# A change to a kernel

A Trainium2 kernel in Tile. Each change is traced through the code before it is run; then its result is given, and at the end why.

## The inputs

From the reference program:

~~~python
D_MODEL = 1024
BATCH = 1
SEQ = 512
DEPTH = 2
DEC_BATCH = 8
DEC_SEQ = 4
PAST_LEN = 1024
PAGE_SIZE = 128
WINDOW = 128
SWA_BLOCK = WINDOW
HD_A = 64
HQ_A = 8
HKV_A = 2
G_A = HQ_A // HKV_A
H_B = 4
DK_B = 64
DV_B = 128
GATE_RANK = 16
GATE_TAU = 16.0
GLA_CHUNK = 64
CONV_W = 3
D_FF = ((8 * D_MODEL // 3 + 127) // 128) * 128
N_EVEN = (DEPTH + 1) // 2
N_ODD = DEPTH // 2
EPS = 1e-6
SPLIT_EVEN = (HQ_A * HD_A, HKV_A * HD_A, HKV_A * HD_A, H_B * DK_B, H_B * DK_B, H_B * DV_B, H_B * DV_B, GATE_RANK)
D_IN_EVEN = sum(SPLIT_EVEN)
D_MIX_EVEN = HQ_A * HD_A + H_B * DV_B
kernel_name = "hybrid_swa_gla_shortconv_convffn_step"
_drawn_inputs = setup_inputs
def setup_inputs(seed: int = 0) -> dict:
    key = jax.random.key(seed)
    ks = jax.random.split(key, 24)
    f32 = jnp.float32
    D = D_MODEL
    F2 = 2 * D_FF
    def nrm(k, shape, scale):
        return jax.random.normal(k, shape, f32) * scale
    return {
        "x_prompt": nrm(ks[0], (BATCH, SEQ, D), 1.0),
        "x_sample": nrm(ks[1], (DEC_BATCH, DEC_SEQ, D), 1.0),
        "cache_swa_k": nrm(ks[2], (N_EVEN, DEC_BATCH, WINDOW, HKV_A, HD_A), 1.0),
        "cache_swa_v": nrm(ks[3], (N_EVEN, DEC_BATCH, WINDOW, HKV_A, HD_A), 1.0),
        "state_gla": nrm(ks[4], (N_EVEN, DEC_BATCH, H_B, DK_B, DV_B), 0.5),
        "state_conv": nrm(ks[5], (N_ODD, DEC_BATCH, CONV_W - 1, D), 1.0),
        "state_ffn": nrm(ks[6], (DEPTH, DEC_BATCH, CONV_W - 1, F2), 1.0),
        "norm_mix_pre": 1.0 + nrm(ks[7], (DEPTH, D), 0.05),
        "norm_mix_post": 1.0 + nrm(ks[8], (DEPTH, D), 0.05),
        "norm_ffn_pre": 1.0 + nrm(ks[9], (DEPTH, D), 0.05),
        "norm_ffn_post": 1.0 + nrm(ks[10], (DEPTH, D), 0.05),
        "w_in_even": nrm(ks[11], (N_EVEN, D, D_IN_EVEN), D ** -0.5),
        "w_gate_up": nrm(ks[12], (N_EVEN, GATE_RANK, H_B * DK_B), GATE_RANK ** -0.5),
        "b_gate": nrm(ks[13], (N_EVEN, H_B * DK_B), 0.1),
        "attn_sinks": nrm(ks[14], (N_EVEN, HQ_A), 0.5),
        "gla_norm": 1.0 + nrm(ks[15], (N_EVEN, H_B * DV_B), 0.05),
        "w_out_even": nrm(ks[16], (N_EVEN, D_MIX_EVEN, D), D_MIX_EVEN ** -0.5),
        "w_in_odd": nrm(ks[17], (N_ODD, D, 3 * D), D ** -0.5),
        "conv_w_odd": nrm(ks[18], (N_ODD, CONV_W, D), CONV_W ** -0.5),
        "w_out_odd": nrm(ks[19], (N_ODD, D, D), D ** -0.5),
        "ffn_up": nrm(ks[20], (DEPTH, D, F2), D ** -0.5),
        "ffn_conv_w": nrm(ks[21], (DEPTH, CONV_W, F2), CONV_W ** -0.5),
        "ffn_conv_b": nrm(ks[22], (DEPTH, F2), 0.02),
        "ffn_down": nrm(ks[23], (DEPTH, D_FF, D), D_FF ** -0.5),
    }
def setup_inputs(seed=0):
    import zlib
    import numpy as np
    out = dict(_drawn_inputs(seed))
    spreads = {}
    factors = {}
    for name, (base, spread) in spreads.items():
        noise = np.random.default_rng([zlib.crc32(name.encode()), seed]).standard_normal(out[name].shape)
        drawn = base * np.exp(spread * noise) if base else spread * noise
        out[name] = __import__('jax').numpy.asarray(drawn.astype(out[name].dtype))
    for name, factor in factors.items():
        out[name] = (out[name] * factor).astype(out[name].dtype)
    return out
~~~

## The kernel

This version passes the check below. Parts that the changes do not touch are left out, as marked.

~~~python
from contextlib import ExitStack
import numpy as np
import concourse.bacc as _bacc
import concourse.bass as bass
import concourse.tile as tile
from concourse import mybir
from concourse._compat import with_exitstack
from concourse.bass_utils import run_bass_kernel_spmd as _run
from concourse.masks import make_identity
F32 = mybir.dt.float32
F32R = mybir.dt.float32r
U32 = mybir.dt.uint32
# ... lines 13 to 15 left out
P = 128
D = 1024
NC = D // P
TP = 512
NB, NT = 8, 4
TS = NB * NT
T = TP + TS
HALF = ((0, 256), (256, 288))
W = 128
HD = 64
# ... lines 26 to 32 stand in the diff
AW = 568
SLOPES = [2.0 ** (-(i + 1)) for i in range(8)]
QA, KA, VA, QB, KB, VB, RB, GLR = 0, 512, 640, 768, 1024, 1280, 1792, 2304
def _constants():
# ... lines 37 to 40 left out
    ndist = np.where(ok, -dist, 2.0 * NEG).astype(np.float32)
    rows = np.arange(P)
    n4, h, t = rows // 32, (rows // 4) % 8, rows % 4
    sl = np.array(SLOPES)[h]
    dbias = np.full((P, 2, P + TS), NEG, np.float32)
# ... lines 46 to 52 left out
    hsel = (h[:, None] == np.arange(8)[None, :]).astype(np.float32)
# ... lines 54 to 69 left out
CA_N = 256 + 2 * (P + TS) + 16
CB_N = 10 * P + 32 * 2 + 8
# ... lines 72 to 111 left out
    conv_s,
    ffn_s,
):
# ... lines 115 to 124 stand in the diff
    uid = [0]
    def nm(s):
        uid[0] += 1
        return f"{s}{uid[0]}"
    def at(dt=F32, w=T, s="a"):
        return apool.tile([P, w], dt, tag="a", name=nm(s))
# ... lines 131 to 137 stand in the diff
        return hpool.tile([P, 288], F32, tag="h", name=nm("h"))
    def vt_(n, s="v"):
        return vpool.tile([P, n], F32, tag="v", name=nm(s))
    def bc_mid(ap2, n):
        return ap2.unsqueeze(1).to_broadcast([ap2.shape[0], n, ap2.shape[1]])
    ident = cpool.tile([P, P], F32, tag="ident", name="ident")
    make_identity(nc, ident)
    ones = cpool.tile([P, 1], F32, tag="ones", name="ones")
    V.memset(ones, 1.0)
    warm = cpool.tile([P, 1], F32, tag="warm", name="warm")
    S.activation(warm, ones, AF.Square)
    mhalf = cpool.tile([P, 8], F32, tag="mhalf", name="mhalf")
    V.memset(mhalf, -0.5)
# ... lines 151 to 200 stand in the diff
            ins.ins,
            first.ins.name,
            mybir.DependencyInfo(mybir.DependencyClass.NoSync, mybir.DependencyReason.DATA),
            reason="issue order",
        )
# ... lines 206 to 235 stand in the diff
        return [[(j, 0), (j, 1)] for j in range(j0, j0 + n)]
    def load_rows(parts):
        n = sum(r for _, r in parts)
        rows = tt(w=P, s="rows")
        k = 0
        for src, r in parts:
            nc.scalar.dma_start(rows[k : k + r, :], src)
            k += r
        return rows, n
    def to_cols(dst, rows, n):
        ps = pst()
        transpose(ps[:, :n], rows[:n, :])
        S.activation(dst, ps[:, :n], AF.Copy)
    def rstd_half(ss, bc, hf, lag=None):
        ps = pst()
        t0, n = HALF[hf]
        starts = (0, 128) if hf == 0 else (256, 384, T - P)
        k = len(starts)
        for i, s0 in enumerate(starts):
            ins = PE.matmul(ps[:, i : i + 1], lhsT=ss[:, s0 : s0 + P], rhs=ones, start=True, stop=True)
# ... lines 256 to 259 left out
        root = G.tensor_tensor(r[:, :k], r[:, :k], mhalf[:, :k], ALU.pow)
        pb = ps[:, 16 : 16 + n]
        for i, s0 in enumerate(starts):
            lhs = r[:, i : i + 1].to_broadcast([P, P])
            if i == 2:
                ins = PE.matmul(pb[:, 256:288], lhsT=lhs, rhs=ident[:, 96:128], start=True, stop=True)
            else:
                ins = PE.matmul(pb[:, i * P : (i + 1) * P], lhsT=lhs, rhs=ident, start=True, stop=True)
        if lag:
            fence(ins, lag[1])
        S.activation(bc[:, t0 : t0 + n], pb, AF.Copy)
# ... lines 271 to 335 stand in the diff
    def new_x():
        return [at(F32R, s="xh") for _ in range(NC)], [at(F32R, s="xl") for _ in range(NC)]
    def split(h, lo, src, sl, g=None):
        if g is None:
            S.activation(h, src, AF.Copy)
            V.tensor_tensor(lo, src, h.bitcast(F32), ALU.subtract)
        else:
            S.activation(h, src, AF.Copy, scale=g)
            V.scalar_tensor_tensor(lo, src, g, h.bitcast(F32), ALU.mult, ALU.subtract)
    def accum_sq(ss, src, c, sl, after=None):
        if c == 0:
            S.activation(ss[:, sl], src, AF.Square)
        else:
            q = ht()
            n = sl.stop - sl.start
            S.activation(q[:, :n], src, AF.Square)
            ins = (V if c == NC - 1 else G).tensor_tensor(ss[:, sl], ss[:, sl], q[:, :n], ALU.add)
            if after is not None and c < NC - 1:
                behind(ins, after)
    xh, xl = new_x()
    bc = at(s="bc")
    def x_chunk(c):
        xt = xts[c // 2]
        for hf in range(2):
            t0, n = HALF[hf]
# ... lines 361 to 367 stand in the diff
            split(xh[c][:, sl], xl[c][:, sl], ps[:, :n], sl, gcol(0, 0, c))
            V.tensor_copy(xres[c][:, sl], ps[:, :n])
    LAG_X = ((0.5, 2.0), (1.5, 3.0))
    xss = at(s="ss")
    def x_hook(kb):
        if kb == 0:
            x_chunk(0)
        for hf in range(2):
            t0, n = HALF[hf]
            accum_sq(xss, xres[kb][:, t0 : t0 + n], kb, slice(t0, t0 + n))
        if kb + 1 < NC:
            x_chunk(kb + 1)
# ... lines 380 to 393 left out
    class Post:
# ... lines 395 to 400 left out
        def ev(self, m, first=True, last=True):
            def f(hf, ps):
                t0, n = HALF[hf]
                sl = slice(t0, t0 + n)
                if first:
                    S.activation(self.m[m][:, sl], ps[:, :n], AF.Copy)
                else:
                    V.tensor_tensor(self.m[m][:, sl], self.m[m][:, sl], ps[:, :n], ALU.add)
                if last:
                    src = ps[:, :n] if first else self.m[m][:, sl]
                    self.square(self.cnt[hf], src, hf, sl)
                    self.collect(m, hf, sl)
                    self.cnt[hf] += 1
                    if self.cnt[hf] == NC:
                        self.finish(hf)
            return f
        def square(self, m, src, hf, sl):
            accum_sq(self.ss, src, m, sl)
        def collect(self, m, hf, sl):
            pass
        def finish(self, hf):
            root = rstd_half(self.ss, self.bc, hf, (3.0, 4.4) if hf == 0 else (5.0, 7.0))
            if hf == 0:
# ... lines 424 to 430 stand in the diff
                lo()
            self.next_norm(0, root)
            vhold[:] = [self.apply(1)]
            self.next_norm(1)
        def apply(self, hf):
            t0, n = HALF[hf]
            sl = slice(t0, t0 + n)
            self.later = []
            order = []
            def chain(ins):
                if order:
# ... lines 442 to 446 left out
            def add(c):
                x = xres[c][:, sl]
                chain(V.tensor_tensor(x, x, self.m[c][:, sl], ALU.add))
                if self.nk is not None:
                    S.activation(self.xh[c][:, sl], x, AF.Copy, scale=gcol(self.nk, self.nl, c))
            def low(c):
# ... lines 453 to 455 left out
                h, lo = self.xh[c][:, sl].bitcast(F32), self.xl[c][:, sl]
# ... lines 457 to 469 left out
        def next_norm(self, hf, after=None):
# ... lines 471 to 478 left out
    class Final(Post):
# ... lines 480 to 542 left out
        def finish(self, hf):
# ... lines 544 to 548 left out
            ps = pg.tile([P, 512], F32, tag="pg", name=nm("pt"))
# ... lines 550 to 554 left out
            step = V.tensor_scalar(r[:, :3], ps[:, :3], 1.0 / D, EPS, ALU.mult, ALU.add)
# ... lines 556 to 563 left out
            for g in range(2):
                for i, t0 in enumerate(self.BLOCKS):
                    y = self.x[i][g]
                    V.scalar_tensor_tensor(y, self.mt[i][g], r[:, i : i + 1], y, ALU.mult, ALU.add)
# ... lines 568 to 570 left out
            V.scalar_tensor_tensor(self.xs, ms[:, :256], r[:, 2:3], self.xs, ALU.mult, ALU.add)
            nc.scalar.dma_start(y_sample.rearrange("n t (q d) -> q (n t) d", q=4), self.xs)
    ALL8 = [[(j, 0)] for j in range(8)] + [[(j, 1)] for j in range(8)]
    LAST8 = seq(4) + [[(j, 0)] for j in range(4, 8)] + [[(j, 1)] for j in range(4, 8)]
    def even_mixer(xh, xl, bc, post):
# ... lines 576 to 597 stand in the diff
            V.tensor_tensor(tmp8, sink, hsel, ALU.mult)
            V.tensor_reduce(srow[:, 0:1], tmp8, AX.X, ALU.add)
            V.tensor_scalar(srow[:, 1:2], srow[:, 0:1], -1.0, None, ALU.mult)
            G.memset(wg[:64, :], 0.0)
# ... lines 602 to 608 stand in the diff
        def ev_to(get, scale=None, rows=P):
            def f(hf, ps):
                sl, n = sl_(hf)
                dst = get()
                if scale is None:
                    V.tensor_tensor(dst[:rows, sl], ps[:rows, :n], bc[:rows, sl], ALU.mult)
                else:
                    V.scalar_tensor_tensor(dst[:rows, sl], ps[:rows, :n], scale, bc[:rows, sl], ALU.mult, ALU.mult)
            return f
        raw = []
        def ev_raw(get, rows=P):
# ... lines 620 to 625 left out
        def ev_list(lst, i, scale=None):
# ... lines 627 to 652 left out
        st = {}
# ... lines 654 to 880 left out
        def head_out(o, m, t0):
# ... lines 882 to 885 left out
            if t0 == TP:
                p6 = pt.rearrange("p (a b i s t) -> p a b i s t", a=2, b=2, i=4, t=NT)
                for h in range(4):
# ... lines 889 to 897 left out
                    split(hh[:, d], hl[:, d], o2[:, s], None)
                return
            for h in range(4):
                hh, hl = ohl(4 + h)
                s = slice(h * m, h * m + m)
                d = slice(t0, t0 + m)
                V.tensor_tensor(o2[:, s], pt[:, s], sr[h][:, d], ALU.mult)
# ... lines 905 to 911 stand in the diff
            ps = pst()
            for hb in range(2):
                if j > 0:
                    PE.matmul(
                        ps[:, hb * 256 : hb * 256 + 256],
                        lhsT=st["qe%d" % hb][:, j * P : j * P + P],
# ... lines 918 to 921 left out
                for par in range(2):
                    h = 2 * hb + par
                    c0 = ((j % 2) * 2 + hb) * P
# ... lines 925 to 932 left out
            pS = pg.tile([P, 512], F32, tag="pg", name=nm("pS"))
            for hb in range(2):
                for par in range(2):
                    h = 2 * hb + par
                    c0 = (j % 2) * 256 + h * 64
# ... lines 938 to 958 left out
        def gla_sample():
            S0 = []
            for hb in range(2):
                for kk in range(2):
                    s0 = at(w=512, s="S0").rearrange("p (n e) -> p n e", n=4)
                    src = state_gla[0, 4 * kk : 4 * kk + 4, 2 * hb : 2 * hb + 2]
                    nc.sync.dma_start(s0, src.rearrange("n h d e -> (h d) n e"))
                    S0.append(s0)
            st["S0"] = S0
            vt, As, kd = st["vt"][4], st["As"], st["kd"][2]
# ... lines 969 to 975 stand in the diff
                G.memset(z[:TS, :], 0.0)
                zv = z[:TS, :].rearrange("p (r n s t) -> p r n s t", r=2, n=NB, t=NT)
                for par in range(2):
                    r = slice(64 * par, 64 * par + 64)
                    G.tensor_copy(
                        qv[r, :, par, :], st["qe%d" % hb][r, TP:T].rearrange("p (n t) -> p n t", t=NT)
                    )
                    c0 = par * 64 + hb * TS
                    G.tensor_copy(zv[:, par, :, par, :], As[:TS, c0 : c0 + TS].rearrange("p (n t) -> p n t", t=NT))
                qz.append(q)
                az.append(z)
            yield
            for a in range(2):
                for hb in range(2):
                    c0 = (2 * a + hb) * P
# ... lines 991 to 1156 left out
        def decode():
            KT = [tt(w=512, s="KT") for _ in range(2)]
            kc, vc = [], []
            for lst, src in ((kc, cache_k), (vc, cache_v)):
                for k in range(2):
                    c = at(w=512, s="kv").rearrange("p (n f) -> p n f", n=4)
                    nc.sync.dma_start(c, src[0, 4 * k : 4 * k + 4].rearrange("n w h d -> w n (h d)"))
                    lst.append(c)
            for k in range(2):
                ps = pst()
# ... lines 1167 to 1173 stand in the diff
                for kv in range(2):
                    r = slice(64 * kv, 64 * kv + 64)
                    G.tensor_copy(qz5[r, :, kv, c, :], qa[c][r, TP:T].rearrange("p (n t) -> p n t", t=4))
            yield
            ps = pst()
            K = P + TS
            for n in range(NB):
                r = slice(32 * (n % 4), 32 * (n % 4) + 32)
                c0 = (n // 4) * K
                ql = qz[:, n * 32 : n * 32 + 32]
# ... lines 1184 to 1188 left out
            s3 = s.rearrange("p (g s) -> p g s", g=2)
# ... lines 1190 to 1231 left out
        kb[0] = at(s="ev")
        jobs = [(8, xh, xl, ev_raw(lambda: kb[0])), (8, xh, xl, ev_raw(lambda: glrT, rows=64), True)]
# ... lines 1234 to 1241 left out
        def tick():
            for g in list(threads):
                if next(g, 1) is not None:
                    threads.remove(g)
        pace = [1.0, 0.0]
        def paced():
            pace[1] += pace[0]
            while pace[1] >= 1.0 - 1e-6:
                pace[1] -= 1.0
                tick()
        def step(n, rate=1.0, hook=None):
            js = jobs[pos[0] : pos[0] + n]
# ... lines 1254 to 1262 stand in the diff
        def gla():
            st["on"] = []
            yield from vtoks()
# ... lines 1266 to 1280 left out
        step(2, hook=x_hook)
        for hf in range(2):
# ... lines 1283 to 1312 left out
        def second():
            paced()
            groups[0] += 1
            if groups[0] >= 2:
                head(5)
            if groups[0] == 8:
                while g in threads:
                    if next(g, 1) is not None:
                        threads.remove(g)
                head(5)
                pace[0] = 0.75
            if groups[0] == 4:
                threads.append(decode())
# ... lines 1326 to 1332 left out
        def third():
# ... lines 1334 to 1339 left out
        run([(4, oh[:4], ol[:4], post.ev(m, False, True)) for m in range(8)], ALL8, tick=third)
    early = {}
    def ffn_rows(l):
        cw = cpool.tile([P, 2, 2 * C2], F32, tag="cw", name=nm("cw"))
        wr = ffn_conv_w[l].rearrange("i (c p) -> (i c) p", p=P)
        br = ffn_conv_b[l : l + 1].rearrange("e (c p) -> (e c) p", p=P)
# ... lines 1346 to 1362 stand in the diff
    def odd_rows():
        stT = cpool.tile([P, NB * 2 * 8], F32, tag="scT", name="scT")
        to_cols(stT, *load_rows([(state_conv[0].rearrange("n i (c p) -> (n i c) p", p=P), P)]))
        early["odd"] = stT
    def ffn(l, xh, xl, bc, post):
        cw, stT = early["ffn", l]
        def cv(i, c):
            return cw[:, i // 2, (i % 2) * C2 + c : (i % 2) * C2 + c + 1]
        stv = stT.rearrange("p (n i c) -> p n i c", n=NB, i=2)
        uc = kpool.tile([P, 18 * C2], F32, tag="k", name=nm("uc"))
        ucv = uc.rearrange("p (g i c) -> p g i c", g=9, i=2)
        us = {}
        gs = {}
        def smp(t):
# ... lines 1377 to 1421 stand in the diff
            c0 += n
            if last:
                out_states(uc, ffn_p[l, 0].rearrange("i (c p) -> (i c) p", p=P),
                           ffn_s[l].rearrange("n i (c p) -> (n i c) p", p=P), 2 * C2)
                if isinstance(post, Final):
# ... lines 1427 to 1433 stand in the diff
        for g in range(0, len(spans), 4):
            ps = pst()
            o = tt(w=512, s="so")
            for i, (r0, r1) in enumerate(spans[g : g + 4]):
                transpose(ps[: r1 - r0, i * P : i * P + P], uc[:, r0:r1])
            for i, (r0, r1) in enumerate(spans[g : g + 4]):
                c = slice(i * P, i * P + P)
                S.activation(o[: r1 - r0, c], ps[: r1 - r0, c], AF.Copy)
                if r0 == 0:
# ... lines 1443 to 1445 left out
    FIRST4 = [[(j, 0) for j in range(5)], [(j, 1) for j in range(3)]]
    FIRST4 += [[(j, 1)] for j in range(3, 5)]
    SPARE = [(j, 1) for j in range(1, 3)]
    def odd_mixer(xh, xl, bc, post):
        stT = early["odd"]
        stv = stT.rearrange("p (n i c) -> p n i c", n=NB, i=2)
        uc = cpool.tile([P, 18 * 8], F32, tag="ucc", name="ucc")
        ucv = uc.rearrange("p (g i c) -> p g i c", g=9, i=2)
# ... lines 1454 to 1459 left out
        def smp(t):
            return t[:, TP + 2 : TP + 2 + 6 * NB].rearrange("p (n k) -> p n k", k=6)
        def tv(t, t0=TP):
            return t[:, t0 : t0 + TS].rearrange("p (n t) -> p n t", t=NT)
# ... lines 1464 to 1466 left out
        def ev(kind, c):
            def f(hf, ps):
                t0, n = HALF[hf]
                sl = slice(t0, t0 + n)
                if kind == 0:
                    if hf == 0:
                        tmp["s", c] = tt(s="s1")
                        u = tt(w=AW, s="cu")
                        G.memset(u[:, 0:2], 0.0)
                        G.tensor_copy(smp(u)[:, :, 0:2], stv[:, :, :, c])
                        tmp["u", c] = u
                    V.tensor_tensor(tmp["s", c][:, sl], ps[:, :n], bc2[:, sl], ALU.mult)
                    return
                u = tmp["u", c]
                if kind == 1:
                    s1 = tmp["s", c]
                    if hf == 0:
                        tmp["y", c] = tt(w=AW, s="y")
                        V.tensor_tensor(u[:, 2:258], ps[:, 0:256], s1[:, 0:256], ALU.mult)
                    else:
                        V.tensor_tensor(u[:, 258:514], ps[:, 0:256], s1[:, 256:512], ALU.mult)
                        V.tensor_tensor(smp(u)[:, :, 2:6], tv(ps, 256), tv(s1), ALU.mult)
                        G.tensor_copy(
                            ucv[:, :, :, c], u[:, TP : TP + 54].rearrange("p (g k) -> p g k", k=6)[:, :, 0:2]
                        )
                    y = tmp["y", c]
                    a, e = (0, 256) if hf == 0 else (256, 560)
                    S.activation(y[:, a:e], u[:, a + 2 : e + 2], AF.Copy, scale=wc(2, c))
                    for i in (1, 0):
                        V.scalar_tensor_tensor(y[:, a:e], u[:, a + i : e + i], wc(i, c), y[:, a:e], ALU.mult, ALU.add)
                    V.tensor_tensor(y[:, a : a + 256], y[:, a : a + 256], bc[:, a : a + 256], ALU.mult)
                    if hf == 1:
                        V.tensor_tensor(smp(y)[:, :, 0:4], smp(y)[:, :, 0:4], tv(bc), ALU.mult)
                    return
                y = tmp["y", c]
                if hf == 0:
                    zh[c], zl[c] = at(F32R, s="zh"), at(F32R, s="zl")
                    tmp["z", c] = tt(s="z")
                z = tmp["z", c]
                V.tensor_tensor(z[:, t0 : t0 + 256], ps[:, 0:256], y[:, t0 : t0 + 256], ALU.mult)
                if hf == 1:
                    V.tensor_tensor(tv(z), tv(ps, 256), smp(y)[:, :, 0:4], ALU.mult)
                split(zh[c][:, sl], zl[c][:, sl], z[:, sl], None)
            return f
        jobs = []
# ... lines 1512 to 1517 left out
        run([(8, zh, zl, post.ev(m)) for m in range(8)], LAST8)
    p1 = Post(1, 0, 2, 0)
# ... lines 1520 to 1552 left out
_OUTS = {
    "y_prompt": (1, TP, D),
    "y_sample": (NB, NT, D),
# ... lines 1556 to 1559 left out
    "ffn_p": (2, 1, 2, 2 * F),
    "swa_k_s": (1, NB, W, 2, HD),
    "swa_v_s": (1, NB, W, 2, HD),
    "gla_s": (1, NB, 4, 64, P),
    "conv_s": (1, NB, 2, D),
# ... lines 1565 to 1571 stand in the diff
    for name, shape in _OUTS.items():
        aps.append(nc.dram_tensor(name, shape, F32, kind="ExternalOutput").ap())
    with tile.TileContext(nc, schedule_with_timeline_sim=True) as tc:
        tile_hybrid_step(tc, *aps)
    return nc
def kernel(**inputs):
    arrays = {n: np.ascontiguousarray(np.asarray(inputs[n])) for n in _INS}
    arrays["const_a"], arrays["const_b"] = _constants()
# ... lines 1580 to 1582 left out
~~~

## The check

Each version is built for the chip and then run in the instruction-level simulator with its race detector on. The run must end, and the outputs must be finite and agree with the reference within bounds. A version can fail by a data race, a semaphore race, a deadlock, NaN or inf, wrong values, a read of memory that it has not written, or a refusal by the build. The simulator fills memory that was never written with NaN and refuses most reads of bytes that still belong to an earlier tile. Tile gives a tile its slot at its first write; tiles of one tag take their slots in the order in which the code first writes them, while other ready work may be reordered; a deadlock over slots is found when the kernel is built. The race detector takes semaphore waits and drains, with what follows from them, as order. Queue order serves between TensorE's matmuls and transposes, except in the row-tile case below; on another engine it does not order a compute instruction's write after an earlier compute instruction's read, whatever the distance. It also counts as data races, when nothing orders them, two engines on one PSUM bank and 32-partition quadrant, reads included; two matmuls from different row tiles of one tiling mode into one bank and quadrant; and two Pool instructions in which different Q7 cores both read or both write the same 16 partitions, the cores being counted from each operand's start partition. A wait on an engine's compute instruction covers its earlier compute instructions. Most reads of SBUF or PSUM bytes last written under another tensor's name are refused, padding included.

## Change 1, to the kernel above

~~~diff
--- before.py
+++ after.py
@@ -26,7 +26,9 @@
 F = 2816
 FC = F // P
 C2 = 2 * FC
-PARTS = (5, 5, 4, 4, 4)
+PARTS = (4, 4, 4, 4, 4, 2)
+UN = 4 * P
+MID = T // 2
 GLV = (64, 32, 16, 8, 4, 2, 1)
 EPS = 1e-6
 NEG = -1e30
@@ -115,10 +117,10 @@
     nc = tc.nc
     V, S, G, PE = nc.vector, nc.scalar, nc.gpsimd, nc.tensor
     cpool = ctx.enter_context(tc.tile_pool(name="cpool", bufs=1))
-    apool = ctx.enter_context(tc.tile_pool(name="apool", bufs=40))
-    wpool = ctx.enter_context(tc.tile_pool(name="wpool", bufs=5))
+    apool = ctx.enter_context(tc.tile_pool(name="apool", bufs=47))
+    wpool = ctx.enter_context(tc.tile_pool(name="wpool", bufs=10))
     kpool = ctx.enter_context(tc.tile_pool(name="kpool", bufs=2))
-    hpool = ctx.enter_context(tc.tile_pool(name="hpool", bufs=3))
+    hpool = ctx.enter_context(tc.tile_pool(name="hpool", bufs=6))
     vpool = ctx.enter_context(tc.tile_pool(name="vpool", bufs=8))
     pg = ctx.enter_context(tc.tile_pool(name="pg", bufs=5, space=bass.MemoryType.PSUM))
     px = ctx.enter_context(tc.tile_pool(name="px", bufs=3, space=bass.MemoryType.PSUM))
@@ -131,7 +133,7 @@
     def tt(w=T, s="t"):
         return apool.tile([P, w], F32, tag="t", name=nm(s), bufs=10)
     def sm_(w=256, s="m"):
-        return apool.tile([P, w], F32, tag="m", name=nm(s), bufs=3)
+        return hpool.tile([P, w], F32, tag="h", name=nm(s))
     def pst(s="ps"):
         return px.tile([P, 512], F32, tag="px", name=nm(s))
     def ht():
@@ -151,50 +153,77 @@
     def transpose(out, in_):
         k = in_.shape[0]
         PE.transpose(out, in_, ident[:k, :k])
-    loaders = []
+    units = []
     wready = []
     hold = []
     vhold = []
+    def raw_tile():
+        return wpool.tile([P, UN], F32, tag="wr", name=nm("wr"), bufs=8)
     def prepare(upto, eng=V):
-        while len(wready) <= min(upto, len(loaders) - 1):
-            n, load = loaders[len(wready)]
-            wr = wpool.tile([P, 8 * P], F32, tag="wr", name=nm("wr"), bufs=2)
-            wl = wpool.tile([P, 8 * P], F32R, tag="wl", name=nm("wl"))
-            wh = wpool.tile([P, 8 * P], F32R, tag="wh", name=nm("wh"))
-            load(wr)
-            ins = S.activation(wh[:, :n], wr[:, :n], AF.Copy)
+        while len(wready) <= min(upto, len(units) - 1):
+            load = units[len(wready)]
+            src = load()
+            wl = wpool.tile([P, UN], F32R, tag="wl", name=nm("wl"))
+            wh = wpool.tile([P, UN], F32R, tag="wh", name=nm("wh"))
+            ins = S.activation(wh, src, AF.Copy)
             if hold:
                 behind(ins, hold[0])
-            ins = eng.tensor_tensor(wl[:, :n], wr[:, :n], wh[:, :n].bitcast(F32), ALU.subtract)
+            ins = eng.tensor_tensor(wl, src, wh.bitcast(F32), ALU.subtract)
             if vhold and eng is V:
                 behind(ins, vhold[0])
-            if load is load_glr:
-                wk, lk = (t.rearrange("p (k c) -> p k c", k=8) for t in (wh, wl))
+            if load in packed_units:
+                wk, lk = (t.rearrange("p (k c) -> p k c", k=4) for t in (wh, wl))
                 eng.tensor_copy(wk[:, :, 16:32], lk[:, :, 0:16])
             wready.append((wh, wl))
-    def cols(w, c0, r0=0, nkb=8):
-        n = 2 * P if nkb == 4 else P
-        def load(wr):
+    packed_units = []
+    def unit(w, r0, c0, nkb=4):
+        def load():
+            wr = raw_tile()
             nc.sync.dma_start(
-                wr[:, : nkb * n].rearrange("p (k c) -> p k c", k=nkb),
-                w[r0 : r0 + nkb * P, c0 : c0 + n].rearrange("(k p) c -> p k c", p=P),
+                wr.rearrange("p (k c) -> p k c", k=nkb),
+                w[r0 : r0 + nkb * P, c0 : c0 + UN // nkb].rearrange("(k p) c -> p k c", p=P),
             )
-        return (nkb * n, load)
+            return wr
+        return load
+    def cols(w, c0):
+        return [unit(w, r0, c0) for r0 in (0, 4 * P)]
     def down(w, r0, nkb):
-        step = 2 if nkb == 4 else 1
-        return [cols(w, m * P, r0, nkb) for m in range(0, NC, step)]
+        if nkb == 8:
+            return [u for m in range(NC) for u in cols(w, m * P)]
+        step = 4 // nkb
+        return [unit(w, r0, m * P, nkb) for m in range(0, NC, step)]
+    def quads(w, c1, c2):
+        t = {}
+        def add(k, x, y, op):
+            t[k] = wpool.tile([P, UN], F32, tag="ws", name=nm("ws"), bufs=3)
+            G.tensor_tensor(t[k], t[x], t[y], op)
+        def first():
+            for k, r0, c0 in (("11", 0, c1), ("21", 0, c2), ("22", 4 * P, c2), ("12", 4 * P, c1)):
+                t[k] = unit(w, r0, c0)()
+            return t["11"]
+        def second():
+            add("s1", "21", "22", ALU.add)
+            add("s2", "s1", "11", ALU.subtract)
+            return t["s2"]
+        def fifth():
+            add("s3", "11", "21", ALU.subtract)
+            return t["s3"]
+        def sixth():
+            add("s4", "12", "s2", ALU.subtract)
+            return t["s4"]
+        return [first, second, lambda: t["s1"], lambda: t["12"], fifth, sixth, lambda: t["22"]]
     nxt = [0]
     def mm3(ps, w, i, xh, xl, kb, n, sl, first, last, packed=False):
         wh, wl = w
         wh, wl = wh[:, i * P : i * P + P], wl[:, i * P : i * P + P]
-        ins = PE.matmul(ps[:, :n], lhsT=wh, rhs=xh[kb][:, sl], start=first, stop=False)
+        ins = PE.matmul(ps[:, :n], lhsT=wh, rhs=xh[kb][:, sl], start=first, stop=False, skip_group_check=True)
         for f in fences:
             f[0] -= 3 * n / 2400.0
             if f[0] < 0.0:
                 behind(ins, f[1])
-        PE.matmul(ps[:, :n], lhsT=wh, rhs=xl[kb][:, sl], start=False, stop=last and packed)
+        PE.matmul(ps[:, :n], lhsT=wh, rhs=xl[kb][:, sl], start=False, stop=last and packed, skip_group_check=True)
         if not packed:
-            PE.matmul(ps[:, :n], lhsT=wl, rhs=xh[kb][:, sl], start=False, stop=last)
+            PE.matmul(ps[:, :n], lhsT=wl, rhs=xh[kb][:, sl], start=False, stop=last, skip_group_check=True)
     fences = []
     def behind(ins, first):
         tc.add_manual_dep(
@@ -206,30 +235,42 @@
     def fence(ins, us):
         fences.append([us, ins])
     late = []
-    def run(jobs, order, ahead=2, hook=None, tick=None, spare=()):
+    def run(jobs, order, ahead=4, hook=None, tick=None, spare=()):
         base = nxt[0]
-        per = 2 if jobs[0][0] == 4 else 1
-        nxt[0] += len(jobs) // per
+        nkb = jobs[0][0]
+        per = 2 if nkb == 2 else 1
+        nu = max(1, nkb // 4)
+        nxt[0] += nu * len(jobs) // per
+        def at_unit(j, kb):
+            if per == 2:
+                return base + j // 2, kb * 2 + j % 2
+            return base + j * nu + kb // 4, kb % 4
         for grp in order:
-            prepare(base + max(j for j, _ in grp) // per + ahead)
+            prepare(at_unit(max(j for j, _ in grp), nkb - 1)[0] + ahead)
             pss = []
             for j, hf in grp:
                 pss.append(pst() if (j, hf) in spare else pg.tile([P, 512], F32, tag="pg", name=nm("pg")))
-            nkb = jobs[grp[0][0]][0]
             for kb in range(nkb):
                 if hook:
                     hook(kb)
                 for (j, hf), ps in zip(grp, pss):
                     _, xh, xl, ev, *packed = jobs[j]
                     t0, n = HALF[hf]
-                    i = kb * per + j % per
-                    mm3(ps, wready[base + j // per], i, xh, xl, kb, n, slice(t0, t0 + n), kb == 0, kb == nkb - 1, *packed)
+                    u, i = at_unit(j, kb)
+                    mm3(ps, wready[u], i, xh, xl, kb, n, slice(t0, t0 + n), kb == 0, kb == nkb - 1, *packed)
             while late and grp[0][1] == 1:
                 late.pop(0)()
             for (j, hf), ps in zip(grp, pss):
                 jobs[j][3](hf, ps)
             if tick:
                 tick()
+    def product(ps, xs, first, ahead=8):
+        u = nxt[0]
+        nxt[0] += 1
+        prepare(u + ahead)
+        xh, xl = zip(*xs)
+        for kb in range(4):
+            mm3(ps, wready[u], kb, xh, xl, kb, MID, slice(0, MID), first and kb == 0, kb == 3)
     def halves(n):
         return [[(j, hf)] for j in range(n) for hf in range(2)]
     def seq(n, j0=0):
@@ -271,65 +312,83 @@
         return root
     xres = [cpool.tile([P, T], F32, tag=f"x{c}", name=f"xres{c}") for c in range(NC)]
     wi = w_in_even[0]
-    def load_qa(c):
-        def load(wr):
-            wr = wr.rearrange("p (k c) -> p k c", k=8)
+    def load_qa(c, r0):
+        def load():
+            wr = raw_tile()
+            wv = wr.rearrange("p (k c) -> p k c", k=4)
             for kv in range(2):
                 o = QA + 256 * kv + 64 * c
                 nc.sync.dma_start(
-                    wr[:, :, kv * 64 : kv * 64 + 64], wi[:, o : o + 64].rearrange("(k p) c -> p k c", p=P)
+                    wv[:, :, kv * 64 : kv * 64 + 64],
+                    wi[r0 : r0 + 4 * P, o : o + 64].rearrange("(k p) c -> p k c", p=P),
                 )
-        return (8 * P, load)
-    def load_glr(wr):
-        G.memset(wr, 0.0)
-        wr = wr.rearrange("p (k c) -> p k c", k=8)
-        nc.sync.dma_start(wr[:, :, :16], wi[:, GLR : GLR + 16].rearrange("(k p) c -> p k c", p=P))
+            return wr
+        return load
+    def load_glr(r0):
+        def load():
+            wr = raw_tile()
+            G.memset(wr, 0.0)
+            nc.sync.dma_start(
+                wr.rearrange("p (k c) -> p k c", k=4)[:, :, :16],
+                wi[r0 : r0 + 4 * P, GLR : GLR + 16].rearrange("(k p) c -> p k c", p=P),
+            )
+            return wr
+        packed_units.append(load)
+        return load
     def load_out_even(m):
-        def load(wr):
-            wr = wr.rearrange("p (k c) -> p k c", k=4)
+        def load():
+            wr = raw_tile()
             for kv in range(2):
                 nc.sync.dma_start(
-                    wr[kv * 64 : kv * 64 + 64, :, :],
-                    w_out_even[0][256 * kv : 256 * kv + 256, m * P : m * P + 2 * P].rearrange("(c p) m -> p c m", p=64),
+                    wr.rearrange("p (k c) -> p k c", k=4)[kv * 64 : kv * 64 + 64, :, :],
+                    w_out_even[0][256 * kv : 256 * kv + 256, m * P : m * P + P].rearrange("(c p) m -> p c m", p=64),
                 )
-        return (8 * P, load)
-    loaders.append(cols(wi, KB))
-    loaders.append((8 * P, load_glr))
+            return wr
+        return load
+    units += cols(wi, KB)
+    units += [load_glr(0), load_glr(4 * P)]
     for o in (KB + P, QB, QB + P, VB, VB + P, VB + 2 * P, VB + 3 * P, VA, KA):
-        loaders.append(cols(wi, o))
-    loaders.extend(load_qa(c) for c in range(4))
-    loaders.extend(cols(wi, RB + P * c) for c in range(4))
-    loaders.extend(down(w_out_even[0], 512, 4))
-    loaders.extend(load_out_even(m) for m in range(0, 8, 2))
-    def ffn_loaders(l):
+        units += cols(wi, o)
+    for c in range(4):
+        units += [load_qa(c, 0), load_qa(c, 4 * P)]
+    for c in range(4):
+        units += cols(wi, RB + P * c)
+    units += down(w_out_even[0], 512, 4)
+    units += [load_out_even(m) for m in range(8)]
+    def ffn_units(l):
         c0 = 0
-        for n in PARTS:
+        for pi, n in enumerate(PARTS):
             for c in range(c0, c0 + n):
-                loaders.append(cols(ffn_up[l], c * P))
-                loaders.append(cols(ffn_up[l], F + c * P))
-            loaders.extend(down(ffn_down[l], c0 * P, n))
+                if pi == 0:
+                    units.extend(cols(ffn_up[l], c * P) + cols(ffn_up[l], F + c * P))
+                else:
+                    units.extend(quads(ffn_up[l], c * P, F + c * P))
+            units.extend(down(ffn_down[l], c0 * P, n))
             c0 += n
-    ffn_loaders(0)
+    ffn_units(0)
     for c in range(8):
         for o in (D, 2 * D, 0):
-            loaders.append(cols(w_in_odd[0], o + c * P))
-    loaders.extend(down(w_out_odd[0], 0, 8))
-    ffn_loaders(1)
+            units += cols(w_in_odd[0], o + c * P)
+    units += down(w_out_odd[0], 0, 8)
+    ffn_units(1)
     gv = cpool.tile([P, 92], F32, tag="gv", name="gv")
     xts = []
     def load_x(g):
-        xt = wpool.tile([P, 4, 256], F32, tag="wh" if g < 2 else "wl", name=nm("xt"))
-        nc.sync.dma_start(xt, x_prompt[0].rearrange("(j p) d -> p j d", p=P)[:, :, g * 256 : g * 256 + 256])
+        xt = []
+        for hf in range(2):
+            xt.append(wpool.tile([P, 2, 256], F32, tag="wh" if hf == 0 else "wl", name=nm("xt")))
+            src = x_prompt[0].rearrange("(j p) d -> p j d", p=P)
+            nc.sync.dma_start(xt[hf], src[:, 2 * hf : 2 * hf + 2, g * 256 : g * 256 + 256])
         xts.append(xt)
     load_x(0)
     r0 = load_rows([(norm_mix_pre.rearrange("l (c p) -> (l c) p", p=P), 16)])
     xs_tok = kpool.tile([P, 1024], F32, tag="k", name="xs_tok")
     nc.scalar.dma_start(xs_tok[:TS, :], x_sample.rearrange("n t d -> (n t) d"))
     to_cols(gv[:, 0:16], *r0)
-    prepare(0)
+    prepare(1)
     for g in range(1, 4):
         load_x(g)
-    prepare(1)
+    prepare(3)
     def gcol(kind, l, c):
         k = kind * 16 + l * 8 + c
         return gv[:, k : k + 1]
@@ -361,7 +420,7 @@
             ps = pst()
             o = (c % 2) * P
             for k in range(2):
-                transpose(ps[:, k * P : k * P + P], xt[:, 2 * hf + k, o : o + P])
+                transpose(ps[:, k * P : k * P + P], xt[hf][:, k, o : o + P])
             if hf == 1:
                 transpose(ps[:, 256:288], xs_tok[:TS, c * P : c * P + P])
             sl = slice(t0, t0 + n)
@@ -424,7 +483,7 @@
                 self.xh, self.xl = new_x()
                 self.nss = at(s="nss")
                 self.nbc = at(s="nbc")
-                prepare(nxt[0] + 3, G)
+                prepare(nxt[0] + 7, G)
                 self.apply(0)
                 return
             for lo in self.later:
@@ -576,22 +635,23 @@
         glrT, qb, kb, vb = at(s="glrT"), [None] * 2, [None] * 2, [None] * 4
         ka, va, qa = at(s="ka"), at(s="va"), [None] * 4
         sr = [None] * 4
-        ca = cpool.tile([P, CA_N], F32, tag="ca", name="ca")
-        cb = cpool.tile([P, CB_N], F32, tag="cb", name="cb")
-        ndist = ca[:, :256]
-        dbias = ca[:, 256 : 256 + 2 * (P + TS)].rearrange("p (g s) -> p g s", g=2)
-        hsel = ca[:, CA_N - 16 : CA_N - 8]
-        nslope = ca[:, CA_N - 8 : CA_N]
-        U, L = cb[:, 0:P], cb[:, P : 2 * P]
-        mk = [cb[:, (2 + i) * P : (3 + i) * P] for i in range(8)]
-        o = 10 * P
-        Us, Ls, nsel = cb[:TS, o : o + 32], cb[:TS, o + 32 : o + 64], cb[:TS, o + 64 : o + 72]
+        ca0, ca1 = at(w=272, s="ca"), at(w=320, s="ca")
+        cb0, cb1, cb2 = at(w=328, s="cb"), at(w=512, s="cb"), at(w=512, s="cb")
+        ndist = ca0[:, :256]
+        hsel, nslope = ca0[:, 256:264], ca0[:, 264:272]
+        dbias = ca1.rearrange("p (g s) -> p g s", g=2)
+        U, L = cb0[:, 0:P], cb0[:, P : 2 * P]
+        mk = [(cb1, cb2)[i // 4][:, i % 4 * P : i % 4 * P + P] for i in range(8)]
+        o = 2 * P
+        Us, Ls, nsel = cb0[:TS, o : o + 32], cb0[:TS, o + 32 : o + 64], cb0[:TS, o + 64 : o + 72]
         sink = cpool.tile([P, 8], F32, tag="sink", name="sink")
         nsink = cpool.tile([P, 8], F32, tag="nsink", name="nsink")
         srow = cpool.tile([P, 2], F32, tag="srow", name="srow")
-        wg = cpool.tile([P, 256], F32, tag="wg", name="wg")
+        wg = at(w=256, s="wg")
         def even_consts():
-            nc.sync.dma_start(ca, const_a)
+            nc.sync.dma_start(ca0[:, :256], const_a[:, :256])
+            nc.sync.dma_start(ca0[:, 256:], const_a[:, CA_N - 16 :])
+            nc.sync.dma_start(ca1, const_a[:, 256 : CA_N - 16])
             nc.sync.dma_start(sink, attn_sinks[0:1, :].to_broadcast([P, 8]))
             V.tensor_scalar(nsink, sink, -1.0, None, ALU.mult)
             tmp8 = vt_(8)
@@ -602,7 +662,10 @@
             for r in (0, 16):
                 nc.sync.dma_start(wg[r : r + 16, :], w_gate_up[0])
             nc.sync.dma_start(wg[32:33, :], b_gate)
-            nc.sync.dma_start(cb, const_b)
+            nc.sync.dma_start(cb0[:, : 2 * P], const_b[:, : 2 * P])
+            nc.sync.dma_start(cb0[:, 2 * P :], const_b[:, 10 * P :])
+            nc.sync.dma_start(cb1, const_b[:, 2 * P : 6 * P])
+            nc.sync.dma_start(cb2, const_b[:, 6 * P : 10 * P])
         def sl_(hf):
             t0, n = HALF[hf]
             return slice(t0, t0 + n), n
@@ -905,7 +968,7 @@
                 split(hh[:, d], hl[:, d], o2[:, s], None)
         def gla_chunk(j):
             if j == 0:
-                st["S"] = cpool.tile([P, 512], F32, tag="S", name="S")
+                st["S"] = at(w=512, s="S")
                 G.memset(st["S"], 0.0)
             Sb = st["S"].rearrange("p (b r e) -> p b r e", b=2, r=2)
             vt, A, kd = st["vt"][j], st["A"], st["kd"][j // 2]
@@ -969,7 +1032,7 @@
             po = pst()
             qz, az = [], []
             for hb in range(2):
-                q = cpool.tile([P, NB * 32], F32, tag=f"qz{hb}", name=nm("qz"))
+                q = at(w=NB * 32, s="qz")
                 G.memset(q, 0.0)
                 qv = q.rearrange("p (n s t) -> p n s t", n=NB, t=NT)
                 z = at(w=512, s="az")
@@ -1167,7 +1230,7 @@
                 for i in range(4):
                     transpose(ps[:, i * P : i * P + P], kc[k][:, i, :])
                 S.activation(KT[k], ps, AF.Copy)
-            qz = cpool.tile([P, 256], F32, tag="qz", name=nm("qz"))
+            qz = at(w=256, s="qz")
             G.memset(qz, 0.0)
             qz5 = qz.rearrange("p (n k c t) -> p n k c t", n=NB, k=2, c=4)
             for c in range(4):
@@ -1254,9 +1317,9 @@
             pos[0] += n
             pace[0] = rate
             if hook:
-                run(js, [[(j, hf) for j in range(n) for hf in range(2)]], 2, hook)
+                run(js, [[(j, hf) for j in range(n) for hf in range(2)]], 4, hook)
             else:
-                run(js, halves(n), 3, tick=paced)
+                run(js, halves(n), 6, tick=paced)
         def drain():
             while threads:
                 tick()
@@ -1346,17 +1409,18 @@
         for i, parts in enumerate(([(wr[0 : 2 * C2], 2 * C2)], [(wr[2 * C2 :], C2), (br, C2)])):
             to_cols(cw[:, i, :], *load_rows(parts))
         NR = NB * 2 * C2
-        rows = wpool.tile([P, 6, P], F32, tag="wr", name=nm("srow"), bufs=2)
+        rows = [raw_tile().rearrange("p (j f) -> p j f", j=4) for _ in range(2)]
         src = state_ffn[l].rearrange("n i (c p) -> (n i c) p", p=P)
-        nc.scalar.dma_start(rows[:, 0:5, :], src[0 : 5 * P].rearrange("(j p) f -> p j f", p=P))
-        nc.scalar.dma_start(rows[: NR - 5 * P, 5, :], src[5 * P :])
+        nc.scalar.dma_start(rows[0], src[0 : 4 * P].rearrange("(j p) f -> p j f", p=P))
+        nc.scalar.dma_start(rows[1][:, 0, :], src[4 * P : 5 * P])
+        nc.scalar.dma_start(rows[1][: NR - 5 * P, 1, :], src[5 * P :])
         stT = kpool.tile([P, NR], F32, tag="k", name=nm("stT"))
         for g in range(2):
             ps = pst()
             n = 0
             for k in range(4 * g, min(6, 4 * g + 4)):
                 m = min(P, NR - k * P)
-                transpose(ps[:, n : n + m], rows[:m, k, :])
+                transpose(ps[:, n : n + m], rows[g][:m, k % 4, :])
                 n += m
             S.activation(stT[:, g * 512 : g * 512 + n], ps[:, :n], AF.Copy)
         early["ffn", l] = (cw, stT)
@@ -1377,45 +1441,107 @@
             return t[:, TP + 2 : TP + 2 + 6 * NB].rearrange("p (n k) -> p n k", k=6)
         def tv(t, t0=TP):
             return t[:, t0 : t0 + TS].rearrange("p (n t) -> p n t", t=NT)
+        def open_u(c):
+            u = us[c] = tt(w=AW, s="u")
+            G.memset(u[:, 0:2], 0.0)
+            G.tensor_copy(smp(u)[:, :, 0:2], stv[:, :, :, c])
+            return u
         def ev(c):
             def f(hf, ps):
-                if c not in us:
-                    u = tt(w=AW, s="u")
-                    G.memset(u[:, 0:2], 0.0)
-                    G.tensor_copy(smp(u)[:, :, 0:2], stv[:, :, :, c])
-                    us[c] = u
-                u = us[c]
+                u = us[c] if c in us else open_u(c)
                 if hf == 0:
                     V.tensor_tensor(u[:, 2:258], ps[:, 0:256], bc[:, 0:256], ALU.mult)
                     return
                 V.tensor_tensor(u[:, 258:514], ps[:, 0:256], bc[:, 256:512], ALU.mult)
                 V.tensor_tensor(smp(u)[:, :, 2:6], tv(ps, 256), tv(bc), ALU.mult)
-                G.tensor_copy(ucv[:, :, :, c], u[:, TP : TP + 54].rearrange("p (g k) -> p g k", k=6)[:, :, 0:2])
-                y = tt(w=AW, s="y")
-                S.activation(y[:, 0:560], u[:, 2:562], AF.Identity, scale=cv(2, c), bias=cv(3, c))
-                V.scalar_tensor_tensor(y[:, 0:560], u[:, 1:561], cv(1, c), y[:, 0:560], ALU.mult, ALU.add)
-                V.scalar_tensor_tensor(y[:, 0:560], u[:, 0:560], cv(0, c), y[:, 0:560], ALU.mult, ALU.add)
-                if c < FC:
-                    S.activation(y[:, 0:560], y[:, 0:560], AF.Gelu_apprx_tanh)
-                us[c] = y
-                if c >= FC:
-                    ya, yb = us.pop(c - FC), us.pop(c)
-                    g, gl = at(F32R, s="gh"), at(F32R, s="gl")
-                    V.tensor_tensor(ya[:, 0:TP], ya[:, 0:TP], yb[:, 0:TP], ALU.mult)
-                    V.tensor_tensor(smp(ya)[:, :, 0:4], smp(ya)[:, :, 0:4], smp(yb)[:, :, 0:4], ALU.mult)
-                    split(g[:, 0:TP], gl[:, 0:TP], ya[:, 0:TP], None)
-                    split(tv(g), tv(gl), smp(ya)[:, :, 0:4], None)
-                    gs[c - FC] = (g, gl)
+                conv(c)
             return f
+        def conv(c):
+            u = us[c]
+            G.tensor_copy(ucv[:, :, :, c], u[:, TP : TP + 54].rearrange("p (g k) -> p g k", k=6)[:, :, 0:2])
+            y = tt(w=AW, s="y")
+            S.activation(y[:, 0:560], u[:, 2:562], AF.Identity, scale=cv(2, c), bias=cv(3, c))
+            V.scalar_tensor_tensor(y[:, 0:560], u[:, 1:561], cv(1, c), y[:, 0:560], ALU.mult, ALU.add)
+            V.scalar_tensor_tensor(y[:, 0:560], u[:, 0:560], cv(0, c), y[:, 0:560], ALU.mult, ALU.add)
+            if c < FC:
+                S.activation(y[:, 0:560], y[:, 0:560], AF.Gelu_apprx_tanh)
+            us[c] = y
+            if c >= FC:
+                ya, yb = us.pop(c - FC), us.pop(c)
+                g, gl = at(F32R, s="gh"), at(F32R, s="gl")
+                V.tensor_tensor(ya[:, 0:TP], ya[:, 0:TP], yb[:, 0:TP], ALU.mult)
+                V.tensor_tensor(smp(ya)[:, :, 0:4], smp(ya)[:, :, 0:4], smp(yb)[:, :, 0:4], ALU.mult)
+                split(g[:, 0:TP], gl[:, 0:TP], ya[:, 0:TP], None)
+                split(tv(g), tv(gl), smp(ya)[:, :, 0:4], None)
+                gs[c - FC] = (g, gl)
+        xq = {k: [None] * 4 for k in ("11", "21", "22", "t1", "t2", "t3", "t4")}
+        lo_h, hi_h = slice(0, MID), slice(MID, T)
+        def normed(c, sl):
+            x = tt(s="xn")
+            V.scalar_tensor_tensor(x[:, sl], xres[c][:, sl], gcol(2, l, c), bc[:, sl], ALU.mult, ALU.mult)
+            return x
+        def keep(src, k, *names):
+            h, lo = at(F32R, s="qh"), at(F32R, s="ql")
+            n = MID * len(names)
+            split(h[:, :n], lo[:, :n], src[:, :n], None)
+            for i, name in enumerate(names):
+                s = slice(i * MID, i * MID + MID)
+                xq[name][k] = (h[:, s], lo[:, s])
+        def sums(k):
+            xa, xb = normed(k, slice(0, T)), normed(k + 4, slice(0, T))
+            u, v = tt(s="xu"), tt(s="xv")
+            G.tensor_tensor(u[:, lo_h], xa[:, hi_h], xa[:, lo_h], ALU.subtract)
+            G.tensor_tensor(u[:, hi_h], xb[:, hi_h], u[:, lo_h], ALU.subtract)
+            keep(u, k, "t1", "t2")
+            G.tensor_tensor(v[:, lo_h], xb[:, hi_h], xa[:, hi_h], ALU.subtract)
+            G.tensor_tensor(v[:, hi_h], xb[:, lo_h], u[:, hi_h], ALU.subtract)
+            keep(v, k, "t3", "t4")
+        def plain(k):
+            keep(normed(k + 4, slice(0, T)), k, "21", "22")
+            keep(normed(k, lo_h), k, "11")
+        def bank():
+            return pg.tile([P, 512], F32, tag="pg", name=nm("pg"))
+        def pair(c):
+            h = slice(0, MID)
+            pa, pb, pc, pd = bank(), bank(), bank(), bank()
+            p1, p5, u2, u3 = ht(), ht(), ht(), ht()
+            ua, ub = open_u(c), open_u(FC + c)
+            product(pa, xq["11"], True)
+            S.activation(p1[:, h], pa[:, h], AF.Copy)
+            product(pb, xq["t2"], True)
+            V.tensor_tensor(u2[:, h], pb[:, h], p1[:, h], ALU.add)
+            product(pc, xq["t1"], True)
+            S.activation(p5[:, h], pc[:, h], AF.Copy)
+            product(pa, xq["21"], False)
+            S.activation(ua[:, 2 : 2 + MID], pa[:, h], AF.Copy)
+            product(pb, xq["t3"], False)
+            V.tensor_tensor(u3[:, h], pb[:, h], p1[:, h], ALU.add)
+            product(pc, xq["22"], False)
+            n = TP - MID
+            V.tensor_tensor(ua[:, 2 + MID : 2 + TP], pc[:, :n], u2[:, :n], ALU.add)
+            V.tensor_tensor(smp(ua)[:, :, 2:6], tv(pc, n), tv(u2, n), ALU.add)
+            conv(c)
+            product(pd, xq["t4"], True)
+            G.tensor_tensor(ub[:, 2 + MID : 2 + TP], u3[:, :n], p5[:, :n], ALU.add)
+            G.tensor_tensor(smp(ub)[:, :, 2:6], tv(u3, n), tv(p5, n), ALU.add)
+            V.tensor_tensor(ub[:, 2 : 2 + MID], pd[:, h], u3[:, h], ALU.add)
+            conv(FC + c)
         c0 = 0
         for pi, n in enumerate(PARTS):
-            jobs = []
-            for c in range(c0, c0 + n):
-                jobs += [(8, xh, xl, ev(c)), (8, xh, xl, ev(FC + c))]
             if pi == 0:
-                run(jobs, FIRST4 + seq(len(jobs) - 5, 5), spare=SPARE)
+                jobs = []
+                for c in range(c0, c0 + n):
+                    jobs += [(8, xh, xl, ev(c)), (8, xh, xl, ev(FC + c))]
+                todo = [None] + list(range(4))
+                def tick():
+                    if len(todo) > 0:
+                        k = todo.pop(0)
+                        if k is not None:
+                            sums(k)
+                run(jobs, FIRST4 + seq(len(jobs) - 5, 5), spare=SPARE, tick=tick)
             else:
-                run(jobs, seq(len(jobs)))
+                for c in range(c0, c0 + n):
+                    pair(c)
             last = pi == len(PARTS) - 1
             gh = [gs[c][0] for c in range(c0, c0 + n)]
             gl = [gs[c][1] for c in range(c0, c0 + n)]
@@ -1427,7 +1553,11 @@
                     post.begin()
                 else:
                     odd_rows()
-            run([(n, gh, gl, post.ev(m, pi == 0, last)) for m in range(8)], ALL8 if last else seq(8))
+            rest = list(range(4)) if pi == 0 else []
+            def tick2():
+                if rest:
+                    plain(rest.pop(0))
+            run([(n, gh, gl, post.ev(m, pi == 0, last)) for m in range(8)], ALL8 if last else seq(8), tick=tick2)
     def out_states(uc, dst_p, dst_s, n0):
         total = 9 * n0
         spans = [(0, n0)] + [(r, min(r + P, total)) for r in range(n0, total, P)]
@@ -1565,7 +1695,7 @@
     "ffn_s": (2, NB, 2, 2 * F),
 }
 def _build(arrays):
-    nc = _bacc.Bacc("TRN2", target_bir_lowering=False, num_devices=1)
+    nc = _bacc.Bacc("TRN2", target_bir_lowering=False, num_devices=1, dynamic_dma_scratch_size=4096)
     aps = []
     for name, a in arrays.items():
         aps.append(nc.dram_tensor(name, a.shape, mybir.dt.from_np(a.dtype), kind="ExternalInput").ap())
~~~

### Trace

1. Hunks in order.
 - `PARTS` becomes (4,4,4,4,4,2); `UN`=512, `MID`=272.
 - Pools: tag "a" 40→47, "wl"/"wh" 10 each, "wr" 8 at half width, "ws" 3, "h" 6 and shared with `sm_`.
 - Weights come in units of four 128-column blocks; `quads` adds Winograd sums.
 - `mm3` gains `skip_group_check`; `run` gets `at_unit`; `product` is new.
 - Loaders and `load_x` are split; `prepare` counts are doubled.
 - Constants, `wg`, `S` and `qz` move from cpool to tag "a".
 - `ffn_rows` uses two raw tiles.
 - `ffn` gains `sums`, `plain`, `keep`, `pair`; a tick follows the groups of part 0.
 - The DMA scratch becomes 4096.

2. Unit indexing. For nkb=8, `at_unit(j, 5)` gives base+2j+1, block 1; `cols` yields rows 0 and 512, so it matches. For nkb=4, one unit per m. For nkb=2 (last part), `unit(w, r0, m*P, 2)` holds 256 columns for each k, and `kb * 2 + j % 2` picks k*256+(j%2)*128. The 8 jobs consume 4 units, and `down` makes `range(0, 8, 2)` = 4. The indexing agrees.

3. Is the Winograd algebra right? Units in order: A11, S2=A21+A22-A11, S1, A12, S3=A11-A21, S4=A12-S2, A22. Products in `pair`: pa=A11·B11, pb=S2·T2, pc=S1·T1, pa+=A12·B21, pb+=S3·T3, pc+=S4·B22, pd=A22·t4. With T1=B12-B11, T2=B22-T1, T3=B22-B12 and t4=B21-T2 (the opposite of the usual sign), C21 = u3+pd, which is what `V.tensor_tensor(ub[:, 2 : 2 + MID], pd[:, h], u3[:, h], ALU.add)` does. C22 = u3+p5, C12 = pc+u2, C11 = pa. All four are right. Tokens 272..511 are columns 0..239 and samples 240..271, as `n = TP - MID` and `tv(pc, n)` take them.

4. PSUM in `pair`. Banks pa, pb, pc reopen with `first`=False after an evacuation. Each tile has its own bank, and the Trainium skill's PSUM page says a matmul without first_mm adds where the bit is set, and that a synchronised read mid-group is allowed. Only the first product's kb=0 has start=True. Four banks out of pg's five are used. The Pool additions read u3 and p5 and write ub, all in SBUF, so Pool touches no PSUM. Each VectorE add takes one PSUM input at most.

5. Rings "wr" and "ws". `first` loads four raw tiles; `prepare(u + 8)` reaches the next pair's `first`, making eight. "22" of the older pair frees at its seventh unit, which is prepared before the next `first`. wh and wl have 10 slots against nine units open. "ws": s4 takes s1's slot, freed by the third unit; the next s1 takes s2's, freed once s4 has read it. No cycle appears.

6. Tag "t", 10 slots. At the first `sums` (after group 1) u3, u4 and y2 can be open, plus xa, xb, u, v: seven. `pair` holds ua, ub and two y's. Enough room.
 Tag "h", six slots, four tiles per `pair`, each with its readers in that pair. Enough.

7. New names. `xt[hf][:, k, o : o + P]` reads the half loaded into `xt[hf]`. `rows[g][:m, k % 4, :]` for k=5 reads m=NR-640=64 rows, and `rows[1][: NR - 5 * P, 1, :]` wrote 64. `mk` splits into cb1 (blocks 2..5) and cb2 (6..9), as the two DMAs fill them. `ca0` columns 256:272 receive the last 16 of const_a. All written before use.

8. Space, in bytes per partition. Tag "a" 47×2176=102272; "t" 22720; wpool 16384+20480+20480+6144=63488; kpool 8192 (1024 wide); "h" 6912 if no `sm_` exceeds 288; xres 17408. Sum 220992. If the scratch is 4096 per partition, the room is 225280, leaving 4288 for the small cpool tiles (about 2500 printed) and vpool. The widths of vpool are left out, so the total cannot be completed. It does show that eight more 2176-byte tiles (17408) have no home outside an existing ring.

9. Tag "a" in `ffn`: how many tiles are live together? `keep` takes `h, lo = at(F32R, s="qh"), at(F32R, s="ql")`. Per k: u (t1,t2) two, v (t3,t4) two, "21"/"22" two, "11" two, so 8; for k=0..3, 32 tiles. Every `pair` reads all seven names, up to part 5, so none of the 32 is released before the last pair.

10. The other holders. `post.ev` writes `self.m[m]` at part 0 (`first`) and adds to it in each later part, so eight m tiles stay live from part 0 on. Their allocation is in lines 395 to 400, left out. They are T wide: "t" with 10 slots could not hold eight beside the u and y tiles, "k" has two slots, "h" and "v" are too few, and step 8 leaves no room for eight in cpool. They fit only in tag "a". That makes 40.

11. Part 0's down pass first. After group 3: sums 16, plain 16, m 4, gs 8, bc 1 = 45; xh and xl are dead. m4 and m5 reach 47. m6 must wait for part 0's gs, whose last readers are group 7's matmuls. Those need two pg banks while group 6 holds two of five, and their weights were prepared earlier by `ahead=4`. So group 7 runs, gs frees, m6 proceeds. This spot only delays; bc is dead after `plain(3)`.

12. Part 1, n=4. `pair(4)` to `pair(7)` each end in `conv(FC + c)` with `g, gl = at(F32R, s="gh"), at(F32R, s="gl")`. After three pairs: 32+8+6=46. The fourth takes `gh` as number 47, then `gl` is number 48. What could free a slot for it? xq is needed by parts 2..5. m is needed to the end. The earlier gh/gl are read by the down `run` that follows.

13. Can down release one before the fourth `gl` exists? `for kb in range(nkb)` with nkb=4 reads `xl[kb]` at kb=3 in every m group, starting with m=0; and gh[0] has its last reader in m=7, queued after m=0 on TensorE. In group order the banks also run out: group 0 holds its two banks until its kb=3 matmul, and five banks hold no eight groups of two. So no gs tile is released until the fourth `gl` is written, and `gl` waits for a release. A closed wait: 48 tiles for `bufs=47`.

14. Does reordering help? Tile gives slots in code order within the tag, and later parts' xq readers come after this `gl` through the down pass and slots of their own gs. No schedule lowers 32+8+8. The old kernel had 16+8+10 plus a few against 40, so the pressure is new.

15. Weighing. The algebra, PSUM groups, unit indices and the other rings hold. Space is close but open. The count in steps 9 to 13 fails on every schedule, provided m sits in tag "a", the only unseen link. The forecast is a slot deadlock found while the kernel is built, at the fourth pair of part 1 of the first `ffn`.

Verdict before the run: it deadlocks (chance of passing: 21 in 100).

### Result

The version deadlocked.

~~~text
DeadlockException: Deadlock detected!
Tile ws1063_5660 (needed by I-5661, InstTensorTensor from kernel.py::199) is waiting for a slot of tag 'ws' of pool 'wpool' (bufs=3); all of that tag's slots are held by ws1036_5540, ws1037_5542, ws1060_5654.
Tile wr1093_5803 (needed by I-5804, InstDMACopy from kernel.py::182) is waiting for a slot of tag 'wr' of pool 'wpool' (bufs=8); all of that tag's slots are held by wr1030_5504, wr1031_5506, wr1068_5670, wr1069_5672, wr1070_5674, wr1071_5676, wr1091_5799, wr1092_5801.
Tile wh1043_5577 (needed by I-5578, InstActivation from kernel.py::168) is waiting for a slot of tag 'wh' of pool 'wpool' (bufs=10); all of that tag's slots are held by wh1000_5255, wh1003_5274, wh1006_5293, wh1009_5312, wh1012_5331, wh1016_5357, wh1033_5509, wh1039_5545, wh981_5188, wh997_5236.
Tile pg1025_5445 (needed by I-5449, InstMatmult from kernel.py::219) is waiting for a slot of tag 'pg' of pool 'pg' (bufs=5); all of that tag's slots are held by pg1020_5388, pg1021_5389, pg1022_5416, pg1023_5417, pg1024_5444.
Tile gl1019_5381 (needed by I-5385, InstTensorTensor from kernel.py::400) is waiting for a slot of tag 'a' of pool 'apool' (bufs=47); all of that tag's slots are held by gh1018_5380, gh914_4875, gh950_5046, gh983_5211, gl915_4876, gl951_5047, gl984_5212, m679_3670, m680_3671, m681_3672, m682_3673, m683_3674, m684_3675, m685_3676, m686_3677, qh732_3987, qh734_3993, qh744_4045, qh746_4051, qh754_4096, qh756_4102, qh774_4195, qh776_4201, qh806_4396, qh809_4402, qh817_4442, qh820_4448, qh828_4488, qh831_4494, qh839_4534, qh842_4540, ql733_3988, ql735_3994, ql745_4046, ql747_4052, ql755_4097, ql757 [cut]
If the tiles on a line above must be live at the same time, raise bufs= for their tag or give some of them another tag.
  line 1710, in kernel: nc = _build(arrays)
  line 1704, in _build: with tile.TileContext(nc, schedule_with_timeline_sim=True) as tc:
~~~

## Trying a fix

Steps 9 to 13 found it: `gl1019` is the 48th tile against `bufs=47`. The printed names give eight `m`, four `gh`, three `gl`; the line is cut after `ql757`. Each "11" pair fills only 272 of 544 columns, so two `k` can share one pair.

~~~diff
--- before.py
+++ after.py
@@ -1499,5 +1499,12 @@
         def plain(k):
             keep(normed(k + 4, slice(0, T)), k, "21", "22")
-            keep(normed(k, lo_h), k, "11")
+            if k % 2 == 1:
+                x = tt(s="xn")
+                for c, s in ((k - 1, lo_h), (k, hi_h)):
+                    V.scalar_tensor_tensor(x[:, s], xres[c][:, lo_h], gcol(2, l, c), bc[:, lo_h], ALU.mult, ALU.mult)
+                h, lo = at(F32R, s="qh"), at(F32R, s="ql")
+                split(h[:, :T], lo[:, :T], x[:, :T], None)
+                for c, s in ((k - 1, lo_h), (k, hi_h)):
+                    xq["11"][c] = (h[:, s], lo[:, s])
         def bank():
             return pg.tile([P, 512], F32, tag="pg", name=nm("pg"))
~~~

Packing "11" for `k` 0 and 1, and for 2 and 3, cuts the kept tiles from 32 to 28. With eight `m` and eight `gh`/`gl` the peak is 44 of 47. No pool grows, and `bc` still dies at `plain(3)`. Both halves are 272 wide and written before `split` reads them. The risk is a second fault that the deadlock hid: likely a left-out part of `Final`, the weight rings in the second `ffn`, or a value or race seen only in the run. Chance of passing: 66 in 100.

The patched version passed the check.

The run confirms the count: with four fewer kept tiles the build and the check pass, and no second fault showed. It did not try the patched version on a chip. The patch cures the fault and leaves all seven products of `pair`. One thing moves: "11" of the even `k` is now split only once `plain` reaches the odd `k`. Raising `bufs=47` to 48 would also meet the count, but its space is unproven.

## Why change 1 failed

The rule comes from the message: a tile waits for a slot while all of its tag's slots are held. It becomes a deadlock when every release stands behind the waiting write. Before the change each part kept 16 tiles of `xh` and `xl`, eight `m` and at most ten of `gh` and `gl`, 34 and a few more against 40, so the last `gl` of a part always found a slot.

On a chip. The build stops while the instructions are being ordered, so no program exists and nothing reaches a chip.

The trace in hindsight. The forecast was right, and steps 9, 10, 12 and 13 decided it. Step 10's place for the `m` tiles rested on left-out lines; the message's list for tag 'a' settles it. Step 13's closed wait is confirmed by the five held banks, and the patched version bears out the count.

Step 8's "about 2500 printed" is low: with each tile padded to 32 bytes, ident 512, `cw` 704, `gv` 384, scT 512, `ucc` 576 and the small ones (ones, warm, mhalf, sink, nsink, srow) 192 give 2880, still under 4288. The patched version passes with the pools unchanged, so their total, vpool included, fits.

Step 11's ending, that part 0 only delays, holds. Its count on the way is off by one: it keeps `bc` among the 45 and then calls it dead after `plain(3)`. Without `bc` the sum after group 3 is 44, so m6 takes the 47th slot and m7, not m6, is the tile that must wait for part 0's gs.

To carry over. When a change adds long-lived tiles to a shared tag, add up all tiles of that tag that must be live together at the last allocation before the first release, and compare the sum with `bufs`, down to one slot.
